# Moving the last layer-0 FFN-shift modulation product forward among the final RG-LRU inputs, with its weight load requested earlier

A Trainium2 kernel in raw Bass, reviewed for correctness before it was run.

## The reference

~~~python
import math, functools
import jax, jax.numpy as jnp
from jax import lax
import numpy as np
D_MODEL = 1024
BATCH = 1
SEQ = 128
DEPTH = 2
DEC_BATCH = 1
DEC_SEQ = 512
PAST_LEN = 128
GRID_W = 64
N_EVEN = (DEPTH + 1) // 2
N_ODD = DEPTH // 2
D_MIX = D_MODEL
D_A = D_MIX // 2
H_A = 4
DH_A = D_A // H_A
CHUNK = 128
D_RG = D_MIX // 2
H_RG = 8
BLK_RG = D_RG // H_RG
CONV_W = 4
RG_C = 8.0
HEAD_DIM = 64
N_HEADS = D_MIX // HEAD_DIM
N_KV = 4
GQA = N_HEADS // N_KV
WINDOW = 128
QBLK = 128
ROPE_BASE = 10000.0
D_FF = 4 * D_MODEL
N_MOD = 6
EPS = 1e-6
NEG_INF = -1e30
kernel_name = 'hybrid_dit_gmlp_rglru_swa_step'
def rmsnorm(x, g):
    xf = x.astype(jnp.float32)
    y = xf * lax.rsqrt(jnp.mean(xf * xf, axis=-1, keepdims=True) + EPS)
    return (y * g.astype(jnp.float32)).astype(x.dtype)
def modulate(x, shift, scale):
    return x * (1 + scale) + shift
def ada_params(cvec, w_mod, b_mod):
    m = jax.nn.silu(cvec) @ w_mod + b_mod
    return jnp.split(m[:, None, :], N_MOD, axis=-1)
def chunk_gmlp(u, v, g, ws, bs):
    B, T, _ = u.shape
    u = jax.nn.gelu(u)
    v = rmsnorm(jax.nn.gelu(v), g)
    vr = v.reshape(B, T // CHUNK, CHUNK, H_A, DH_A)
    mixed = jnp.einsum('hpq,bnqhd->bnphd', ws, vr) + bs.T[None, None, :, :, None]
    return u * mixed.reshape(B, T, D_A)
def dwconv(x, w, b, reverse):
    T = x.shape[1]
    pad = (0, CONV_W - 1) if reverse else (CONV_W - 1, 0)
    xp = jnp.pad(x, ((0, 0), pad, (0, 0)))
    out = b
    for k in range(CONV_W):
        out = out + xp[:, k:k + T] * w[k]
    return out
def _linear_combine(e1, e2):
    a1, b1 = e1
    a2, b2 = e2
    return a1 * a2, a2 * b1 + b2
def rglru_direction(xc, wa, ba, wi, bi, lam, h0, reverse):
    B, T, _ = xc.shape
    xf = xc.astype(jnp.float32)
    xb = xf.reshape(B, T, H_RG, BLK_RG)
    r = jax.nn.sigmoid(jnp.einsum('bthi,hij->bthj', xb, wa.astype(jnp.float32)).reshape(B, T, D_RG) + ba.astype(jnp.float32))
    ig = jax.nn.sigmoid(jnp.einsum('bthi,hij->bthj', xb, wi.astype(jnp.float32)).reshape(B, T, D_RG) + bi.astype(jnp.float32))
    log_a = RG_C * r * jax.nn.log_sigmoid(lam.astype(jnp.float32))
    a = jnp.exp(log_a)
    bterm = jnp.sqrt(-jnp.expm1(2.0 * log_a)) * (ig * xf)
    h0 = h0.astype(jnp.float32)
    if reverse:
        bterm = bterm.at[:, -1].add(a[:, -1] * h0)
    else:
        bterm = bterm.at[:, 0].add(a[:, 0] * h0)
    _, h = lax.associative_scan(_linear_combine, (a, bterm), reverse=reverse, axis=1)
    final = h[:, 0] if reverse else h[:, -1]
    return h, final
def rglru_mixer(xr, gate, h0, conv_w, conv_b, wa, ba, wi, bi, lam):
    hs, finals = [], []
    for d in range(2):
        xc = dwconv(xr, conv_w[d], conv_b[d], reverse=(d == 1))
        h, fin = rglru_direction(xc, wa[d], ba[d], wi[d], bi[d], lam[d], h0[:, d], reverse=(d == 1))
        hs.append(h)
        finals.append(fin)
    y = (hs[0] + hs[1]).astype(xr.dtype) * jax.nn.gelu(gate)
    return y, jnp.stack(finals, axis=1).astype(xr.dtype)
def even_mixer(h, h0, w_in, w_out, gm_g, gm_ws, gm_bs, conv_w, conv_b, wa, ba, wi, bi, lam):
    u, v, gate, xr = jnp.split(h @ w_in, [D_A, 2 * D_A, 2 * D_A + D_RG], axis=-1)
    ya = chunk_gmlp(u, v, gm_g, gm_ws, gm_bs)
    yb, fin = rglru_mixer(xr, gate, h0, conv_w, conv_b, wa, ba, wi, bi, lam)
    return jnp.concatenate([ya, yb], axis=-1) @ w_out, fin
def split_qkv(h, w_qkv):
    B, T, _ = h.shape
    qkv = h @ w_qkv
    kv_w = N_KV * HEAD_DIM
    q = qkv[..., :D_MIX].reshape(B, T, N_HEADS, HEAD_DIM)
    k = qkv[..., D_MIX:D_MIX + kv_w].reshape(B, T, N_KV, HEAD_DIM)
    v = qkv[..., D_MIX + kv_w:].reshape(B, T, N_KV, HEAD_DIM)
    return q, k, v
def rope_2d(x):
    T = x.shape[1]
    rows = T // GRID_W
    row = jnp.repeat(jnp.arange(rows), GRID_W, total_repeat_length=T)
    col = jnp.tile(jnp.arange(GRID_W), rows)
    nf = HEAD_DIM // 4
    inv = ROPE_BASE ** (-jnp.arange(nf, dtype=jnp.float32) / nf)
    def rot(xh, pos):
        ang = pos.astype(jnp.float32)[:, None] * inv[None, :]
        cos = jnp.cos(ang)[None, :, None, :]
        sin = jnp.sin(ang)[None, :, None, :]
        x1 = xh[..., :nf].astype(jnp.float32)
        x2 = xh[..., nf:].astype(jnp.float32)
        return jnp.concatenate([x1 * cos - x2 * sin, x2 * cos + x1 * sin], axis=-1)
    half = HEAD_DIM // 2
    out = jnp.concatenate([rot(x[..., :half], row), rot(x[..., half:], col)], axis=-1)
    return out.astype(x.dtype)
def context_attention(q, k, v, sink):
    B, T = q.shape[:2]
    qg = q.reshape(B, T, N_KV, GQA, HEAD_DIM)
    s = jnp.einsum('btkgd,bskd->bkgts', qg, k).astype(jnp.float32) * (HEAD_DIM ** -0.5)
    sk = jnp.broadcast_to(sink.astype(jnp.float32).reshape(1, N_KV, GQA, 1, 1), s.shape[:-1] + (1,))
    p = jax.nn.softmax(jnp.concatenate([s, sk], axis=-1), axis=-1)[..., :-1]
    o = jnp.einsum('bkgts,bskd->btkgd', p.astype(v.dtype), v)
    return o.reshape(B, T, D_MIX)
def latent_attention(q, k, v, kc, vc, sink):
    B, T = q.shape[:2]
    nb = T // QBLK
    P = kc.shape[1]
    L = 3 * QBLK
    qb = q.reshape(B, nb, QBLK, N_KV, GQA, HEAD_DIM)
    def band(t):
        tp = jnp.pad(t, ((0, 0), (QBLK, QBLK), (0, 0), (0, 0))).reshape(B, nb + 2, QBLK, N_KV, HEAD_DIM)
        return jnp.concatenate([tp[:, :-2], tp[:, 1:-1], tp[:, 2:]], axis=2)
    kw, vw = band(k), band(v)
    blk = jnp.arange(nb)[:, None, None]
    qpos = blk * QBLK + jnp.arange(QBLK)[None, :, None]
    kpos = (blk - 1) * QBLK + jnp.arange(L)[None, None, :]
    valid = (jnp.abs(kpos - qpos) <= WINDOW) & (kpos >= 0) & (kpos < T)
    scale = HEAD_DIM ** -0.5
    s_loc = jnp.einsum('bnqkgd,bnmkd->bnkgqm', qb, kw).astype(jnp.float32) * scale
    s_loc = jnp.where(valid[None, :, None, None], s_loc, NEG_INF)
    s_ctx = jnp.einsum('bnqkgd,bskd->bnkgqs', qb, kc).astype(jnp.float32) * scale
    sk = jnp.broadcast_to(sink.astype(jnp.float32).reshape(1, 1, N_KV, GQA, 1, 1), s_loc.shape[:-1] + (1,))
    p = jax.nn.softmax(jnp.concatenate([s_loc, s_ctx, sk], axis=-1), axis=-1)
    p_loc = p[..., :L].astype(v.dtype)
    p_ctx = p[..., L:L + P].astype(vc.dtype)
    o = jnp.einsum('bnkgqm,bnmkd->bnqkgd', p_loc, vw) + jnp.einsum('bnkgqs,bskd->bnqkgd', p_ctx, vc)
    return o.reshape(B, T, D_MIX)
def odd_mixer_context(h, w_qkv, w_out, sink):
    q, k, v = split_qkv(h, w_qkv)
    return context_attention(q, k, v, sink) @ w_out, k, v
def odd_mixer_latent(h, kc, vc, w_qkv, w_out, sink):
    q, k, v = split_qkv(h, w_qkv)
    q = rope_2d(q)
    k = rope_2d(k)
    return latent_attention(q, k, v, kc, vc, sink) @ w_out
def sq_relu_mlp(h, w1, w2):
    return jnp.square(jax.nn.relu(h @ w1)) @ w2
def setup_inputs(seed: int = 0) -> dict:
    key = jax.random.key(seed)
    ks = jax.random.split(key, 40)
    def nrm(k, shape, scale=1.0):
        return jax.random.normal(k, shape, jnp.float32) * scale
    def gain(k, shape):
        return 1.0 + 0.05 * jax.random.normal(k, shape, jnp.float32)
    a8 = jax.random.uniform(ks[26], (N_EVEN, 2, D_RG), jnp.float32, 0.9, 0.999)
    a = a8 ** (1.0 / RG_C)
    rg_lambda = jnp.log(a) - jnp.log1p(-a)
    return {
        'x_prompt': nrm(ks[0], (BATCH, SEQ, D_MODEL)),
        'x_sample': nrm(ks[1], (DEC_BATCH, DEC_SEQ, D_MODEL)),
        'c': nrm(ks[2], (DEC_BATCH, D_MODEL)),
        'state_rglru': nrm(ks[3], (DEC_BATCH, N_EVEN, 2, D_RG), 0.5),
        'cache_k': nrm(ks[4], (DEC_BATCH, N_ODD, PAST_LEN, N_KV, HEAD_DIM)),
        'cache_v': nrm(ks[5], (DEC_BATCH, N_ODD, PAST_LEN, N_KV, HEAD_DIM)),
        'c_ctx': nrm(ks[6], (D_MODEL,)),
        'w_mod': nrm(ks[7], (DEPTH, D_MODEL, N_MOD * D_MODEL), 0.5 * D_MODEL ** -0.5),
        'b_mod': nrm(ks[8], (DEPTH, N_MOD * D_MODEL), 0.02),
        'norm_mix_pre': gain(ks[9], (DEPTH, D_MODEL)),
        'norm_mix_post': gain(ks[10], (DEPTH, D_MODEL)),
        'norm_ffn_pre': gain(ks[11], (DEPTH, D_MODEL)),
        'norm_ffn_post': gain(ks[12], (DEPTH, D_MODEL)),
        'w_ffn_in': nrm(ks[13], (DEPTH, D_MODEL, D_FF), D_MODEL ** -0.5),
        'w_ffn_out': nrm(ks[14], (DEPTH, D_FF, D_MODEL), D_FF ** -0.5),
        'w_in_even': nrm(ks[15], (N_EVEN, D_MODEL, 2 * D_A + 2 * D_RG), D_MODEL ** -0.5),
        'w_out_even': nrm(ks[16], (N_EVEN, D_A + D_RG, D_MODEL), (D_A + D_RG) ** -0.5),
        'gmlp_norm': gain(ks[17], (N_EVEN, D_A)),
        'gmlp_ws': nrm(ks[18], (N_EVEN, H_A, CHUNK, CHUNK), CHUNK ** -0.5),
        'gmlp_bs': 1.0 + nrm(ks[19], (N_EVEN, H_A, CHUNK), 0.02),
        'rg_conv_w': nrm(ks[20], (N_EVEN, 2, CONV_W, D_RG), CONV_W ** -0.5),
        'rg_conv_b': nrm(ks[21], (N_EVEN, 2, D_RG), 0.02),
        'rg_wa': nrm(ks[22], (N_EVEN, 2, H_RG, BLK_RG, BLK_RG), BLK_RG ** -0.5),
        'rg_ba': nrm(ks[23], (N_EVEN, 2, D_RG), 0.02),
        'rg_wi': nrm(ks[24], (N_EVEN, 2, H_RG, BLK_RG, BLK_RG), BLK_RG ** -0.5),
        'rg_bi': nrm(ks[25], (N_EVEN, 2, D_RG), 0.02),
        'rg_lambda': rg_lambda,
        'w_qkv': nrm(ks[27], (N_ODD, D_MODEL, D_MIX + 2 * N_KV * HEAD_DIM), D_MODEL ** -0.5),
        'w_out_odd': nrm(ks[28], (N_ODD, D_MIX, D_MODEL), D_MIX ** -0.5),
        'attn_sink': nrm(ks[29], (N_ODD, N_HEADS), 0.5),
    }
def reference(x_prompt, x_sample, c, state_rglru, cache_k, cache_v, c_ctx, w_mod, b_mod,
              norm_mix_pre, norm_mix_post, norm_ffn_pre, norm_ffn_post, w_ffn_in, w_ffn_out,
              w_in_even, w_out_even, gmlp_norm, gmlp_ws, gmlp_bs, rg_conv_w, rg_conv_b,
              rg_wa, rg_ba, rg_wi, rg_bi, rg_lambda, w_qkv, w_out_odd, attn_sink):
    xp, xs = x_prompt, x_sample
    n_ctx = xp.shape[0]
    rg_states, ctx_keys, ctx_vals = [], [], []
    for layer in range(DEPTH):
        mod_p = ada_params(c_ctx[None, :], w_mod[layer], b_mod[layer])
        mod_s = ada_params(c, w_mod[layer], b_mod[layer])
        hp = modulate(rmsnorm(xp, norm_mix_pre[layer]), mod_p[0], mod_p[1])
        hs = modulate(rmsnorm(xs, norm_mix_pre[layer]), mod_s[0], mod_s[1])
        if layer % 2 == 0:
            e = layer // 2
            prm = (w_in_even[e], w_out_even[e], gmlp_norm[e], gmlp_ws[e], gmlp_bs[e],
                   rg_conv_w[e], rg_conv_b[e], rg_wa[e], rg_ba[e], rg_wi[e], rg_bi[e], rg_lambda[e])
            h0 = jnp.zeros((n_ctx, 2, D_RG), dtype=xp.dtype)
            yp, fin = even_mixer(hp, h0, *prm)
            ys, _ = even_mixer(hs, state_rglru[:, e], *prm)
            rg_states.append(fin)
        else:
            o = layer // 2
            yp, kc, vc = odd_mixer_context(hp, w_qkv[o], w_out_odd[o], attn_sink[o])
            ys = odd_mixer_latent(hs, cache_k[:, o], cache_v[:, o], w_qkv[o], w_out_odd[o], attn_sink[o])
            ctx_keys.append(kc)
            ctx_vals.append(vc)
        xp = xp + mod_p[2] * rmsnorm(yp, norm_mix_post[layer])
        xs = xs + mod_s[2] * rmsnorm(ys, norm_mix_post[layer])
        hp = modulate(rmsnorm(xp, norm_ffn_pre[layer]), mod_p[3], mod_p[4])
        hs = modulate(rmsnorm(xs, norm_ffn_pre[layer]), mod_s[3], mod_s[4])
        xp = xp + mod_p[5] * rmsnorm(sq_relu_mlp(hp, w_ffn_in[layer], w_ffn_out[layer]), norm_ffn_post[layer])
        xs = xs + mod_s[5] * rmsnorm(sq_relu_mlp(hs, w_ffn_in[layer], w_ffn_out[layer]), norm_ffn_post[layer])
    new_state_rglru = jnp.stack(rg_states, axis=1)
    new_cache_k = jnp.stack(ctx_keys, axis=1)
    new_cache_v = jnp.stack(ctx_vals, axis=1)
    return (xp, xs, new_state_rglru, new_cache_k, new_cache_v)
_drawn_inputs = setup_inputs
def setup_inputs(seed=0):
    import zlib
    import numpy as np
    out = dict(_drawn_inputs(seed))
    spreads = {}
    factors = {'norm_mix_post': 2.737,
     'norm_ffn_post': 2.807,
     'gmlp_norm': 8.0,
     'gmlp_bs': 8.0,
     'rg_ba': 8.0,
     'rg_bi': 7.614,
     'attn_sink': 8.0}
    for name, (base, spread) in spreads.items():
        noise = np.random.default_rng([zlib.crc32(name.encode()), seed]).standard_normal(out[name].shape)
        drawn = base * np.exp(spread * noise) if base else spread * noise
        out[name] = __import__('jax').numpy.asarray(drawn.astype(out[name].dtype))
    for name, factor in factors.items():
        out[name] = (out[name] * factor).astype(out[name].dtype)
    return out
~~~

## The kernel before

This version passed the check below.

Parts that the change does not touch are left out, as marked.

~~~python
from contextlib import ExitStack
import numpy as np
import concourse.bass as bass
from concourse import mybir
P = 128
D = 1024
KD = D // P
TT = 5
TOK = TT * P
LAT = 4
FF = 4 * D
FC = FF // 512
HD = 64
NKV = 4
N_MOD = 6
RAWN = 2
RING = 6
AS = 6
EPS = 1e-6
AWAY = {(0, 4, 1, 0): "h_first", (0, 4, 1, 1): "h_second", (1, 4, 0, 0): "y_first", (1, 4, 0, 1): "gates",
        (1, 4, 1, 1): "y_second"}
AWAY.update({(layer, c, half, kh): ("ff_first", "ff_second")[kh] for layer, c in ((0, 5), (1, 0), (1, 1), (1, 3), (1, 5))
             for half in (0, 1) for kh in (0, 1)})
HALF = TOK // 2
PAIRS = FF // 256
UNITS = 2 * RING
FFN_BLOCKS = 1 + (2 * 8 + (PAIRS - 2) * 11) // 2
G_MIX, G_FFN, CW, CB, BA, BI, LAM, ST, BS, NCOL = 0, 16, 32, 64, 72, 80, 88, 96, 104, 108
def schedule():
    loads, steps = [], []
    n = dict(block=0, a=0, b=0, m=0)
    def load(kind, **spec):
        blocks = 2 if kind in ("acols", "bcols") else 0
        if kind == "mod":
            spec["away"] = AWAY.get((spec["layer"], spec["c"], spec["half"], spec["kh"]))
        loads.append(dict(kind=kind, first=n["block"], blocks=blocks, m=n["m"], **spec))
        n["block"] += blocks
        return len(loads) - 1
    def step(kind, uses_a=0, uses_b=0, uses_m=0, frees=0, **spec):
        s = dict(kind=kind, a=n["a"], b=n["b"], m=n["m"], split=[], **spec)
        n["a"] += uses_a
        n["b"] += uses_b
        n["m"] += uses_m
        if frees:
            done = n.setdefault("freed", 0)
            s["split"] = list(range(done + RING, done + RING + frees))
            n["freed"] = done + frees
        s["frees"] = frees
        steps.append(s)
        return s
    pend = []
    def flush():
        if pend:
            kind, layer, c, half, k = pend.pop()
            step(kind, uses_m=1, layer=layer, c=c, half=half, n=k)
    cb, nread, nvec = [0], [0], [0]
    def mod_load(layer, c, half):
        ld = load("mod", layer=layer, c=c, half=half, kh=0, n=nread[0], vec=None)
        load("mod", layer=layer, c=c, half=half, kh=1, n=nread[0], vec=None)
        return ld
    def mod(layer, c, half, ld=None):
        flush()
        if ld is None:
            ld = mod_load(layer, c, half)
        step("mod", uses_m=1, layer=layer, c=c, half=half, ld=ld, n=cb[0])
        pend.append(("modfin", layer, c, half, cb[0]))
        cb[0] += 1
        nread[0] += 1
    def apair(what, tile, src, col, ld=None, kh=0):
        if ld is None:
            ld = load("acols", src=src, col=col)
        step("A", uses_a=2, frees=2, what=what, tile=tile, j=loads[ld]["first"], kh=kh)
    def bgroup(what, nb, t, j, ph=None):
        step("B", uses_b=1, frees=4 if t == TT - 1 else 0, what=what, nb=nb, t=t, j=j, ph=ph)
    def bhalf(src, nb, kh):
        return loads[load("bcols", src=src, col=512 * nb, kh=kh)]["first"]
    def bload(src, nb):
        j = bhalf(src, nb, 0)
        bhalf(src, nb, 1)
        return j
    tcount = [0]
    def P_(ph, t, parts=("post", "pre")):
        for part in parts:
            if (part == "post" and ph) or (part == "pre" and ph < 4):
                step(part, ph=ph, t=t, yb=n["b"] - 1)
                if part == "pre" and ph != 2 and (t < TT - 1 or not ph):
                    step("norm", ph=ph, t=t)
    def T_(ph, t, cut=True, groups=False):
        step("T", uses_m=0 if groups else 2, uses_b=2 if groups else 0, ph=ph, t=t, tm=n["m"], tb=n["b"] if groups else None, n=tcount[0])
        if cut:
            cut_()
    def turn_(ph, t):
        of = next(s for s in reversed(steps) if s["kind"] == "T" and s["t"] == t)
        step("turn", ph=ph, t=t, tm=of["tm"], tb=of["tb"])
    def cut_(t=None):
        of = next(s for s in reversed(steps) if s["kind"] == "T" and t in (None, s["t"]))
        step("cut", ph=of["ph"], t=of["t"], tm=of["tm"], tb=of["tb"], n=tcount[0])
        tcount[0] += 1 - of["ph"] % 2
    def normed(ph, t):
        behind = 3 if ph == 2 else 2
        early = ph == 2 and t == TT - 1
        if t >= behind:
            T_(ph, t - behind, cut=early)
            if ph % 2 and t < TT - 1:
                turn_(ph, t - behind)
        P_(ph, t, ("post",))
        if ph % 2 and t == TT - 1:
            turn_(ph, t - behind)
        elif t >= behind and not early:
            cut_()
        P_(ph, t, ("pre",))
        if ph == 2 and t:
            step("norm", ph=ph, t=t - 1)
    def gate_out(layer, c, half):
        step("gout", q=gate_no(layer, c, half))
    def gate_in(layer, c, half):
        step("gin", q=gate_no(layer, c, half), layer=layer, c=c, half=half)
    funits, nproduct = [], [0]
    def ffn(layer, fillers, ahead=None):
        fill = list(fillers)
        ph = 1 if layer == 0 else 3
        first_unit, done = 2 * n["block"], len(funits)
        n["block"] += FFN_BLOCKS
        last_out = [i for i, s in enumerate(steps) if s["kind"] == "B" and s["what"] == "wout" and s["ph"] == ph]
        w1_ld, w2_ld = {}, {}
        def w1_load(p):
            w1_ld[p] = load("w1s", layer=layer, p=p)
        def w2_load(p):
            w2_ld[p] = load("w2s", layer=layer, p=p)
        events = []
        def product(p, name):
            step("P", layer=layer, p=p, name=name, count=nproduct[0])
            nproduct[0] += 1
            events.append(len(steps) - 1)
        def group(p, q):
            step("g", uses_b=1, layer=layer, p=p, nh=q // TT, t=q % TT, by_dve=q < 3)
            events.append(len(steps) - 1)
        def direct(p, f, part):
            step("N", layer=layer, p=p, f=f, part=part)
            events.append(len(steps) - 1)
        w1_load(0)
        w1_load(1)
        w2_load(0)
        asked = fill[0] + (mod_load(*fill.pop(0)),)
        step("norm", ph=ph, t=TT - 1)
        last_norm = len(steps) - 1
        direct(0, 0, 0)
        T_(ph, TT - 2, cut=False, groups=True)
        turn_(ph, TT - 2)
        fourth_turn = len(steps) - 1
        cut_(TT - 3)
        direct(0, 1, 0)
        T_(ph, TT - 1, cut=False, groups=True)
        turn_(ph, TT - 1)
        cut_(TT - 2)
        cut_(TT - 1)
        direct(1, 0, 0)
        direct(1, 1, 0)
        step("comb", layer=layer, c=0)
        step("nsq", layer=layer)
        step("comb", layer=layer, c=1, rest=[(p, (f, 0)) for p in (0, 1) for f in (0, 1)])
        direct(0, 0, 1)
        step("comb", layer=layer, c=2)
        direct(0, 1, 1)
        w1_load(2)
        direct(1, 0, 1)
        direct(1, 1, 1)
        mod(*asked)
        step("comb1", layer=layer)
        for q in range(2 * TT):
            group(0, q)
            if q == 6:
                step("t1_low", layer=layer)
            if q == 7:
                flush()
        for p in range(1, PAIRS - 2):
            asked = fill[0] + (mod_load(*fill.pop(0)),) if fill else None
            w2_load(p)
            w1_load(p + 2)
            q = 0
            for name, ngroups in (("P1", 0), ("P6", 0), ("P2", 0), ("P5", 0), ("P7", 1), ("P4", 1), ("P3", 8)):
                product(p + 1, name)
                for _ in range(ngroups):
                    group(p, q)
                    q += 1
                    if q == 3 and asked:
                        mod(*asked)
                    elif q == 7:
                        flush()
# ... lines 190 to 196 left out
        w2_load(PAIRS - 1)
        assert not fill and not pend
        first = bhalf(*ahead, 0) if ahead else None
        for name in ("P1", "P6", "P2", "P5", "P7", "P4", "P3"):
# ... lines 201 to 237 left out
                    for kt in (0, 1):
                        for nh in (0, 1):
                            uses((p, kt, nh), e)
        def holder(k):
            return k - UNITS + (2 if k < 2 * UNITS - 2 else 0)
        place, before = {}, -3
        ring_order = [("w1", 0), ("w1", 1)] + [x for p in range(PAIRS - 2) for x in (("w2", p), ("w1", p + 2))] + \
            [("w2", PAIRS - 2), ("w2", PAIRS - 1)]
        of_load = lambda o: ("w1", o[0]) if len(o) == 2 else ("w2", o[0])
        NS = 8
        for k, o in enumerate(order):
            if k < 8:
                at = (-3, -2, -1, -0.5)[k // 2]
            elif k == 8:
                at = 4
            else:
                at = before if before < NS and (k < 2 or place[order[k - 2]] < before) else before + 1
                if k >= UNITS:
                    at = max(at, used[order[holder(k)]])
                r = ring_order.index(of_load(o))
                if r > 1:
                    freed = max(place[x] for x in place if of_load(x) == ring_order[r - 2])
                    at = max(at, freed + (4 if freed < NS else 6))
                if o[-1] in ("S4", "S3"):
                    cycle = NS + 2 * TT + 17 * (o[0] - 3)
                    at = max(at, cycle + 9 if o[0] > 2 else NS + 5)
                if o == (2, "S2"):
                    at = max(at, NS + 4)
                if o == (2, "S1"):
                    at = before
                if o[-1] in ("S2", "S3", "S4"):
                    at = max(at, place[o[0], {"S2": "A11", "S3": "A22", "S4": "A12"}[o[1]]] + 2)
            place[o] = before = min(at, len(events) - TT)
            assert place[o] < first_use[o], (o, place[o], first_use[o])
        index = lambda e: events[e] if e >= 0 else {-3: last_out[7], -2: last_out[8], -1: last_norm, -0.5: fourth_turn}[e]
        for k, o in enumerate(order):
            u = dict(layer=layer, slot=(first_unit + k + (2 if k >= UNITS else 0)) % UNITS, number=done + k, ld=w1_ld[o[0]] if len(o) == 2 else w2_ld[o[0]], of=o)
            if k >= UNITS:
                u["after"] = steps[events[used[order[holder(k)]]]]
            else:
                u["after"] = steps[last_out[TT - 1 if k < 4 else -1]]
            funits.append(u)
            steps[index(place[o])].setdefault("cast", []).append(u)
            if o[-1] in ("S2", "S3", "S4"):
                steps[index(place[o] - 1)].setdefault("add", []).append(u)
            if o[-1] == "S2":
                steps[index(place[o] - 2)].setdefault("add", []).append(dict(layer=layer, ld=u["ld"], of=(o[0], "S1")))
        by_name = {(u["layer"], *u["of"]): u for u in funits}
        for e, i in enumerate(events):
            s = steps[i]
            if s["kind"] == "P":
                s["unit"] = by_name[layer, s["p"], OPERANDS[s["name"]][0]]
                if s["name"] in OUTPUT:
                    late = {"P4": 1, "P3": 0}.get(s["name"], 2) if s["p"] == PAIRS - 1 else 2
                    steps[events[e + late]].setdefault("rest", []).append((s["p"], s["name"]))
            elif s["kind"] == "N":
                s["units"] = [by_name[layer, s["p"], f"A{s['f'] + 1}{k}"] for k in (1, 2)]
                if s["part"]:
                    steps[events[e + (1 if s["p"] == 0 else 9)]].setdefault("rest", []).append((s["p"], (s["f"], s["part"])))
            elif s["kind"] == "g":
                s["units"] = [by_name[layer, s["p"], kt, s["nh"]] for kt in (0, 1)]
            else:
                s["units"] = [[by_name[layer, p, kt, nh] for p in (PAIRS - 2, PAIRS - 1) for kt in (0, 1)] for nh in (0, 1)]
        return first
    for t in range(TT):
        P_(0, t)
    for t in range(3):
        step("xt", t=t)
    step("sheet", uses_m=1)
    mod(0, 0, 0)
    scale_ld = mod_load(0, 1, 0)
    ld = load("acols", src=("w_in",), col=1536)
    for t in range(3, TT):
        step("xt", t=t)
    steps[-1]["split"] = [0, 1]
    mod(0, 1, 0, scale_ld)
    flush()
    for f in range(4):
        step("h0", f=f)
    mod(0, 0, 1)
    step("A0", i=0, j=0)
    mod(0, 1, 1)
    flush()
    step("A0", i=1, j=0)
    for f in range(4, KD):
        step("h0", f=f)
    steps[-1]["split"] = [2, 3, 4, 5]
    apair("xr", 0, ("w_in",), 1536, ld, kh=1)
    step("lambda")
    apair("xr", 2, ("w_in",), 1536 + 256)
    def rg(tile, d):
        step("rg", uses_a=2, tile=tile, d=d)
    def root(tile):
        step("root", tile=tile)
    fill = [(0, 2, 0), (0, 2, 1), (0, 3, 0), (0, 3, 1)]
    after = {("v", 0): [(rg, 0, 0)], ("v", 1): [(rg, 0, 1), (mod, *fill[0])], ("v", 2): [(root, 0)], ("v", 4): [(rg, 1, 0)],
             ("u", 0): [(mod, *fill[1]), (rg, 1, 1), (step, "vroot")], ("u", 1): [(root, 1)], ("u", 2): [(rg, 2, 0), (mod, *fill[2])],
             ("u", 3): [(rg, 2, 1)], ("u", 4): [(root, 2)]}
    for what, nb in (("v", 1), ("u", 0)):
        j = bload(("w_in",), nb)
        for t in range(TT):
            bgroup(what, nb, t, j)
            if (what, t) == ("v", 0):
                step("wst", uses_m=1)
            for act_, *spec in after.get((what, t), []):
                act_(*spec)
            if (what, t) == ("u", 1):
                step("vnorm")
    ld = load("acols", src=("w_in",), col=1024)
    ld2 = load("acols", src=("w_in",), col=1024 + 256)
    j_out = bload(("w_out_even",), 0)
    apair("gate", 0, ("w_in",), 1024, ld)
    step("yb", tile=0, of=steps[-1]["a"])
    for d in (0, 1):
        rg(3, d)
    step("gmlp", uses_a=4)
    gate_out(0, 2, 0)
    gate_out(0, 2, 1)
    step("ybh", tile=0)
    flush()
    for t in (0, 1):
        step("ya", uses_m=1, t=t)
    apair("gate", 2, ("w_in",), 1024 + 256, ld2)
    gated = steps[-1]["a"]
    root(3)
    step("ybl", tile=0)
    step("yb", tile=2, of=gated)
    step("ybh", tile=2)
    gate_in(0, 2, 0)
    gate_in(0, 2, 1)
    step("ybl", tile=2)
    mod(*fill[3])
    for nb in (0, 1):
        j = bload(("w_out_even",), nb) if nb else j_out
        for t in range(TT):
            bgroup("wout", nb, t, j, ph=1)
            if nb == 0 and t + 2 < TT:
                step("ya", uses_m=1, t=t + 2)
            if nb == 0 and t in (1, 3):
                mod(0, 4, t // 2)
            if nb == 0 and t in (0, 4):
                flush()
            if nb:
                normed(1, t)
    j_kv = ffn(0, [(0, 5, 0), (0, 5, 1), (1, 0, 0), (1, 0, 1), (1, 1, 0), (1, 1, 1), (1, 3, 0), (1, 3, 1)], (("w_qkv",), 2))
    bhalf(("w_qkv",), 2, 1)
    j_first = bhalf(("w_qkv",), 0, 0)
    step("l1in")
    units = [(g, t) for t in range(TT) for g in range(NKV)]
    last = len(units) - 1
    def unit(kind, i, **uses):
        step(kind, n=i, g=units[i][0], t=units[i][1], **uses)
    def turn(i, kts):
        step("TR", uses_m=1 if i < NKV else 0, n=i, g=units[i][0], t=units[i][1],
             kts=[kt for kt in kts if kt < len(key_tiles(units[i][1]))])
    def around(i):
        unit("S", i, heads=(0, 1))
        unit("max", i, heads=(0, 1))
        if i:
            unit("sums", i - 1)
        if 2 < i <= 2 + NKV:
            unit("PV", i - 3, uses_m=1)
        if i > 1 + NKV:
            turn(i - 2, (0, 1))
        if i > 2 + NKV:
            unit("rest", i - 3)
        unit("S", i, heads=(2, 3))
        unit("exps", i, heads=(0, 1))
        if i < last:
            unit("Q", i + 1, uses_m=1)
        asked = n["m"] - 1
        unit("max", i, heads=(2,))
        if 2 < i <= 2 + NKV:
            unit("rest", i - 3)
        if i > 1:
            turn(i - 2, (2, 3) if i > 1 + NKV else (0,))
        if i < last:
            unit("queries", i + 1, u=asked)
        unit("max", i, heads=(3,))
        unit("exps", i, heads=(2, 3))
        if i > 1 + NKV:
            unit("PV", i - 2, uses_m=1)
    k_read = {}
    def keys_turned(t, group=None):
        k_read[t] = n["m"]
        step("kT", uses_m=1, t=t, group=group)
    for nb in (2, 0, 1):
        j = j_kv if nb == 2 else j_first if nb == 0 else bload(("w_qkv",), nb)
        if nb == 0:
            bhalf(("w_qkv",), 0, 1)
        for t in range(TT):
            bgroup("qkv", nb, t, j)
            group = n["b"] - 1
            if nb == 2 and t < 3:
                T_(2, TT - 3 + t)
            if nb == 2 and t == 0:
                step("norm", ph=2, t=TT - 1)
            if nb == 2 and t in (2, 3):
                mod(1, 4, t - 2)
            if nb == 2 and t == 4:
                flush()
            if nb == 2 and t > 1:
                keys_turned(t - 2, group - 2)
            if nb == 0 and t < 3:
                keys_turned(TT - 2 + t)
            if nb == 0 and t in (0, 1):
                mod(1, 2, t)
            if nb == 0 and t == 2:
                gate_out(1, 2, 0)
            if nb == 0 and t == 3:
                flush()
            if nb == 0 and t == 4:
                gate_out(1, 2, 1)
            between = nb == 1 and 0 < t < NKV
            if between:
                around(t)
            step("rope", nb=nb, t=t, group=group, pu=k_read[t - 2] if nb == 2 and t > 2 else None)
            if nb == 0 and t == 4:
                unit("Q", 0, uses_m=1)
                unit("queries", 0, u=n["m"] - 1)
            if nb == 1 and t == 0:
                around(0)
        if nb == 2:
            step("kvout", group=group - t)
    for i in range(NKV, last + 1):
        around(i)
    def wout(nb, t, j, **spec):
        bgroup("wout", nb, t, j, ph=3)
        steps[-1].update(spec)
    j0 = bload(("w_out_odd",), 0)
    wout(0, 0, j0, pt=True)
    unit("sums", last)
    turn(last - 1, range(4))
    unit("rest", last - 2)
    wout(0, 1, j0, pt=True)
    turn(last, range(4))
    for i in (last - 1, last):
        unit("PV", i, uses_m=1)
        unit("rest", i)
    for nb in (0, 1):
        j = bload(("w_out_odd",), nb) if nb else j0
# ... lines 479 to 485 left out
    ffn(1, [(1, 5, 0), (1, 5, 1)])
    mod_step = {ld: i for i, s in enumerate(steps) if s["kind"] == "mod" for ld in (s["ld"], s["ld"] + 1)}
    ring = [i for i, ld in enumerate(loads) if not ld.get("away")]
    owner = {ld["first"] + b: i for i, ld in enumerate(loads) for b in range(ld["blocks"])}
    pending = [(i, j) for i, s in enumerate(steps) for j in s["split"] if j in owner]
    nused = 0
# ... lines 492 to 506 left out
    fourth_out = [i for i, s in enumerate(steps) if s["kind"] == "B" and s["what"] == "wout"][3]
    last_inputs = [i for i, s in enumerate(steps) if s["kind"] == "rg"][-1]
    for i, j in pending:
        rank = [b for w, b in pending if w == i].index(j)
# ... lines 511 to 517 left out
        if steps[i]["kind"] == "B" and steps[i]["what"] == "wout" and steps[i]["nb"] and rank < 2:
            place = next(k for k in range(i, len(steps)) if steps[k]["kind"] == "cut" and steps[k]["t"] == TT - 1)
        at = max([at, place] + [mod_step[ld] for ld in ring[max(0, ring.index(owner[j]) - 9):max(0, ring.index(owner[j]) - (0 if loads[owner[j] - 1].get("away") else 1))] if ld in mod_step])
        steps[at]["split"].append((j, steps[i]))
        if at == i and i in groups and rank < 2 and steps[i]["what"] != "u":
            steps[i]["soon"][j] = steps[i]["used"] + rank + 1
    return loads, steps, funits
OPERANDS = {"P1": ("A11", "B11"), "P2": ("A12", "B21"), "P3": ("S4", "B22"), "P4": ("A22", "T4"), "P5": ("S1", "T1"),
            "P6": ("S2", "T2"), "P7": ("S3", "T3")}
OUTPUT = {"P2": (0, 0), "P7": (1, 1), "P4": (1, 0), "P3": (0, 1)}
# ... lines 528 to 539 left out
def hybrid_step(nc, A):
    f32, f32r, bf16 = mybir.dt.float32, mybir.dt.float32r, mybir.dt.bfloat16
    ALU, ACT, AX = mybir.AluOpType, mybir.ActivationFunctionType, mybir.AxisListType
    LOADS, STEPS, FUNITS = schedule()
    ctx = ExitStack()
    with ctx:
        def sb(name, shape, dt=f32):
            return ctx.enter_context(nc.sbuf_tensor(name, shape, dt))
        def alias(name, shape, dt=f32):
            with nc.sbuf_tensor(name, shape, dt) as t:
                return t
        def sem(name):
            return ctx.enter_context(nc.semaphore(name))
        XT = alias("XT", [P, TT * D], f32r)
        XTF = alias("XTF", [P, TT * D])
        X = sb("X", [P, TT, D])
        EARLY_H = alias("EARLY_H", [P, 2 * KD * TOK])
        HH = sb("HH", [P, KD, TOK], f32r)
        HL = sb("HL", [P, KD, TOK], f32r)
        WHF = alias("WHF", [P, RING * 1024])
        WHU = alias("WHU", [P, UNITS, 512], f32r)
        WH = sb("WH", [P, RING, 1024], f32r)
        WLU = alias("WLU", [P, UNITS, 512], f32r)
        WL = sb("WL", [P, RING, 1024], f32r)
        RAW = sb("RAW", [P, RAWN, 2048])
        MX = alias("MX", [P, 2 * AS * TOK])
        MXR = alias("MXR", [P, 2 * AS * TOK], f32r)
        AH = sb("AH", [P, AS, TOK], f32r)
        AL = sb("AL", [P, AS, TOK], f32r)
        ACCR = alias("ACCR", [P, TT, D], f32r)
        ACC = sb("ACC", [P, TT, D])
        GG = sb("GG", [P, 4, D])
        QS = alias("QS", [P, 2, 512], f32r)
        HFR = alias("HFR", [P, 4 * HALF], f32r)
        HFF = alias("HFF", [P, 4 * HALF])
        HF = sb("HF", [P, KD, P])
        Q2B = sb("Q2B", [P, 512])
        PART = sb("PART", [P, 512])
        GC = sb("GC", [P, 8, 2, 4])
        GCB = sb("GCB", [P, 2, 2, 2, 4])
        GCN = sb("GCN", [P, 2, 2, 2, 4])
        IDN = sb("IDN", [P, P])
        CC = sb("CC", [P, 2, KD])
        CSG = sb("CSG", [P, 2, KD])
        CL = sb("CL", [P, KD, 32])
        MODC = sb("MODC", [P, 2, 4, KD, 2])
        PC = sb("PC", [P, NCOL])
        BC = sb("BC", [P, 2, N_MOD * KD])
        STAT = sb("STAT", [P, TT, 6])
        YSQ = sb("YSQ", [P, TT, 2])
        EPSC = sb("EPSC", [P, 1])
        LG = sb("LG", [P, 4, 8])
        NCL = sb("NCL", [P, 8])
        NS = sb("NS", [P, 8])
        SV = sb("SV", [P, TT, 3])
        AST = sb("AST", [P, 2, 6, 4])
        SINK = sb("SINK", [P, 16])
        NSINK = sb("NSINK", [P, 16])
        ONES = sb("ONES", [P, 32])
        PS = ctx.enter_context(nc.psum_tensor("PS", [P, 8, 512], f32))
        PSF = PS[:, :, :].rearrange("p b n -> p (b n)")
        U = ACC[:, :, 0:512]
        V = ACC[:, :, 512:1024]
        XR = MX[:, 0:2560].rearrange("p (j n) -> p j n", j=4)
        GT = MX[:, 2560:5120].rearrange("p (j n) -> p j n", j=4)
        BD = MX[:, 5120:7168].rearrange("p (w d j n) -> p w d j n", w=2, d=2, j=4)
        GMN = MX[:, 7168:7680]
        YBH, YBL = (MXR[:, c:c + 2560].rearrange("p (j n) -> p j n", j=4) for c in (0, 2560))
        YAH, YAL = ACCR[:, :, 512:1024], MXR[:, 5120:7680].rearrange("p (t n) -> p t n", t=TT)
        GGF = GG[:, :, :].rearrange("p v n -> p (v n)")
        RG = [GGF[:, i * TOK:(i + 1) * TOK] for i in range(6)]
        RR, II, TH = RG[0:2], RG[2:4], RG[4:6]
        WST, WSR = HF[:, 0:4, :], HF[:, 4:8, :]
        SHEET, SHEET2 = HF[0:NCOL, 0, :], HF[0:2 * N_MOD * KD, 1, :]
        KH = AH[:, :, :].rearrange("p s n -> p (s n)")[:, 0:3072].rearrange("p (g n) -> p g n", g=NKV)
        KL = AL[:, :, :].rearrange("p s n -> p (s n)")[:, 0:3072].rearrange("p (g n) -> p g n", g=NKV)
        QK2 = GGF[:, 0:512]
        ROPE = GGF[:, 512:1024].rearrange("p (w t n) -> p w t n", w=2, t=LAT)
        KTOK = GGF[:, 1024:2048].rearrange("p (s n) -> p s n", s=4)
        Q2 = [PART[:, :], Q2B[:, :]]
        Z = GGF.rearrange("p (u h n) -> p u h n", u=2, h=4)
        XCR = alias("XCR", [P, 2 * TOK], f32r)
        XCB = sb("XCB", [P, 2 * TOK])
        XC = [XCB[:, i * TOK:(i + 1) * TOK] for i in range(2)]
        YG = XCB[:, 0:D]
        MASK = XCB[:, 0:896]
        FH = MXR[:, 0:4 * TOK].rearrange("p (s n) -> p s n", s=4)
        FL = MXR[:, 4 * TOK:8 * TOK].rearrange("p (s n) -> p s n", s=4)
        FZ = MX[:, 4 * TOK:8 * TOK].rearrange("p (s n) -> p s n", s=4)
        def quarter(v):
            return v.rearrange("p (k n) -> p k n", k=4)
        LATE = slice(HALF, TOK)
        HLF = EARLY_H[:, KD * TOK:2 * KD * TOK].rearrange("p (k n) -> p k n", k=KD)
        SHI = {"T1": HH[:, 0:4, LATE], "T2": quarter(XT[:, 0:4 * HALF]), "T3": quarter(XCR[:, :]), "T4": quarter(XT[:, 8 * HALF:12 * HALF])}
        SLO = {"T1": HL[:, 0:4, LATE], "T2": quarter(XT[:, 4 * HALF:8 * HALF]), "T3": quarter(HFR[:, :]), "T4": quarter(XT[:, 12 * HALF:16 * HALF])}
        SRAW = {"T1": quarter(GGF[:, 2048:2048 + 4 * HALF]), "T2": quarter(XTF[:, 4 * HALF:8 * HALF]), "T3": quarter(HFF[:, :]),
              "T4": quarter(XTF[:, 12 * HALF:16 * HALF])}
        MOVING = {"B11": (HH[:, 0:4, 0:HALF], HL[:, 0:4, 0:HALF]), "B21": (HH[:, 4:8, 0:HALF], HL[:, 4:8, 0:HALF]),
                  "B22": (HH[:, 4:8, LATE], HL[:, 4:8, LATE]), **{name: (SHI[name], SLO[name]) for name in SHI}}
        PAIR_COLS = (slice(0, 64), slice(64, 192), slice(192, HALF))
        PAIR_TILES = ((0, 2), (0, 1, 3), (1, 2, 4))
        ACCF = ACC.rearrange("p t n -> p (t n)")
# ... lines 642 to 657 left out
        PT_LOAD = next(i for i, ld in enumerate(LOADS) if ld.get("src") == ("w_out_odd",)) + 1
        LAST = TT * NKV - 1
# ... lines 660 to 672 left out
        HALF_H = KD * TOK // 2
        EARLY = {2: MX[:, 0:2048], 3: MX[:, 2048:4096], 4: GGF[:, 0:2048],
                 5: EARLY_H[:, HALF_H:HALF_H + 2048], 6: EARLY_H[:, 3 * HALF_H:3 * HALF_H + 2048],
                 7: GGF[:, 2048:4096]}
        PLACES = dict(h_first=EARLY_H[:, 0:2048], h_second=EARLY_H[:, HALF_H:HALF_H + 2048], gates=GGF[:, 2048:4096],
# ... lines 678 to 680 left out
        RAW_NO = {ld: r for r, ld in enumerate(i for i in range(len(LOADS)) if i not in EARLY)}
        RAW_LD = sorted(RAW_NO)
        FF_LOADS = [[i for i, ld in enumerate(LOADS) if ld.get("away") == place] for place in ("ff_first", "ff_second")]
# ... lines 684 to 745 left out
        FFN_FIRST = [next(i for i, ld in enumerate(LOADS) if ld["kind"] == "w1s" and ld["layer"] == layer) for layer in (0, 1)]
        BASES = [min(u["number"] for u in FUNITS if u["layer"] == layer) for layer in (0, 1)]
        def nth(j):
            return j - FFN_BLOCKS * sum(j >= first + FFN_BLOCKS for first in FFN_AT)
        FFN_AT = [LOADS[i]["first"] - FFN_BLOCKS for i in FFN_FIRST]
        PRODUCTS = {(s["layer"], s["p"], s["name"]): s["count"] + 1 for s in STEPS if s["kind"] == "P"}
        NUMBER = {(u["layer"], *u["of"]): u["number"] for u in FUNITS}
        LAST_UNIT = {}
        for u in FUNITS:
            LAST_UNIT[u["ld"]] = max(LAST_UNIT.get(u["ld"], 0), u["number"] + 1)
        ADDS = {}
# ... lines 757 to 759 left out
        GROUP_B = {(s["layer"], s["p"]): s["b"] for s in STEPS if s["kind"] == "g"}
        RESTS = {}
# ... lines 762 to 764 left out
        TURNS = {(s["ph"], s["t"]): s for s in STEPS if s["kind"] == "T"}
        LAST_TURNS = {s["t"]: s["m"] + 1 for s in STEPS if s["kind"] == "T" and s["ph"] == 2}
        LAST_GATES = [s["a"] + 1 for s in STEPS if s["kind"] == "A" and s["what"] == "gate"][-1]
        LAST_OUT = [[s["b"] for s in STEPS if s["kind"] == "B" and s["what"] == "wout" and s["ph"] == ph][-1] for ph in (1, 3)]
        FIRST_OUT = next(s["b"] for s in STEPS if s["kind"] == "B" and s["what"] == "wout")
        EARLY_OUT = [s["b"] for s in STEPS if s.get("pt")]
        CHUNK_B = [s["b"] + 1 for s in STEPS if s["kind"] == "G2" and s["t"] == TT - 1]
        PV_M = [s["m"] for s in STEPS if s["kind"] == "PV"]
        KT_M = [s["m"] for s in STEPS if s["kind"] == "kT"][-1]
        SHEET_M = [s["m"] for s in STEPS if s["kind"] == "sheet"][0]
        PART_M = [s["m"] for s in STEPS if s["kind"] == "modfin"]
        MOD_M = [s["m"] for s in STEPS if s["kind"] == "mod"]
        FFN_MODS = [[s["m"] for s in STEPS if s["kind"] == "mod" and LOADS[s["ld"]].get("away") == "ff_first" and
                     (s["layer"], s["c"]) in (((0, 5), (1, 0), (1, 1), (1, 3)), ((1, 5),))[layer]] for layer in (0, 1)]
        YA_M = [s["m"] for s in STEPS if s["kind"] == "ya"]
        Q_M = [s["m"] for s in STEPS if s["kind"] == "Q"]
        TR_M = [s["m"] for s in STEPS if s["kind"] == "TR" and s["n"] < NKV]
        GATE_PART = [s["m"] for s in STEPS if s["kind"] == "modfin" and (s["layer"], s["c"]) == (1, 2)][-1]
        QKV_B = [s["b"] for s in STEPS if s["kind"] == "B" and s["what"] == "qkv"][-1]
# ... lines 784 to 789 left out
        OUT_LATE = LOADS[PT_LOAD + 1]["first"] % RING
        assert OUT_LATE + 2 <= RING
        ZX = WHF[:, 1024 * OUT_LATE:1024 * OUT_LATE + 2048].rearrange("p (h n) -> p h n", h=4)
# ... lines 793 to 853 left out
        DIRECTS = {(s["layer"], s["p"], s["f"], s["part"]): i + 1 for i, s in enumerate(s for s in STEPS if s["kind"] == "N")}
        BLOCK_LOAD = {}
# ... lines 856 to 866 left out
        def dram_view(ld):
            k = ld["kind"]
            if k == "mod":
                w = A["w_mod"][ld["layer"]].rearrange("(p k) n -> p k n", k=KD)
                c0 = ld["c"] * D + ld["half"] * 512
# ... lines 872 to 884 left out
        def raw_dst(i, ld):
            k = {"mod": 4, "w2s": 2, "w1s": KD, "acols": KD, "bcols": 4}[ld["kind"]]
            return raw(i).rearrange("p (k n) -> p k n", k=k)
        def a_bank(a):
# ... lines 889 to 908 left out
        DIRECT = (slice(0, 2 * P), slice(2 * P, TOK))
        NP = PAIRS - 2
# ... lines 911 to 922 left out
        XD = nc.dram_tensor("xd", (TT, P, D), f32).ap()
        GATES = [nc.dram_tensor(f"gates{q}", (2, 512), f32).ap() for q in range(8)]
        block = ctx.enter_context(nc.Block())
        @block.sync
        def _(sp):
# ... lines 928 to 930 left out
            for i, ld in enumerate(LOADS):
# ... lines 932 to 962 left out
                if RAW_NO[i] >= RAWN:
                    old = LOADS[RAW_LD[RAW_NO[i] - RAWN]]
                    if old["kind"] in ("w1s", "w2s"):
                        sp.wait_ge(u_lo, LAST_UNIT[RAW_LD[RAW_NO[i] - RAWN]])
                    elif old["kind"] == "mod" and old["kh"] == 0:
                        sp.wait_ge(mod_read, old["n"] + 1)
                    elif old["kind"] == "mod":
                        upto(sp, m_ready, old["m"])
                    else:
# ... lines 972 to 996 left out
        def _(act):
# ... lines 998 to 1062 left out
            for s in STEPS:
# ... lines 1064 to 1215 left out
                elif k == "ybh":
                    for tile in (s["tile"], s["tile"] + 1):
                        act.wait_ge(yb_made, tile + 1)
                        nc.scalar.copy(YBH[:, tile, :], GT[:, tile, :]).then_inc(yb_hi, 1)
                elif k == "rg":
                    j, d = s["tile"], s["d"]
                    if j and d == 0:
# ... lines 1223 to 1385 left out
        def _(dve):
            own = [0]
            V_ = nc.vector
# ... lines 1389 to 1439 left out
            for s in STEPS:
# ... lines 1441 to 1446 left out
                elif k == "lambda":
# ... lines 1448 to 1464 left out
                    V_.tensor_scalar(NCL[:, :], acc, -0.5, None, ALU.mult).then_inc(lam_ready, 1)
                elif k == "mod":
                    u = s["m"]
                    dve.wait_ge(m_ready[u % 2], u // 2 + 1)
# ... lines 1469 to 1619 left out
                elif k == "ybl":
                    for tile in (s["tile"], s["tile"] + 1):
                        dve.wait_ge(yb_hi, tile + 1)
                        V_.tensor_tensor(YBL[:, tile, :], GT[:, tile, :], YBH[:, tile, :].bitcast(f32), ALU.subtract).then_inc(yb_lo, 1)
                elif k == "rg":
                    j, d = s["tile"], s["d"]
                    upto(dve, a_free, s["a"] + 1)
# ... lines 1627 to 1783 left out
        def _(pe):
            MM = nc.tensor.matmul
            TR = nc.tensor.transpose
# ... lines 1787 to 1800 left out
            RANGE = ((0, 256), (256, TOK))
# ... lines 1802 to 1810 left out
            for s in STEPS:
                k = s["kind"]
                if k == "sheet":
# ... lines 1814 to 1819 left out
                    TR(m_bank(u)[:, P:P + nb], SHEET2, IDN[0:nb, 0:nb]).then_inc(m_ready[u % 2], 1)
                elif k == "mod":
                    u = s["m"]
                    m_acquire(u)
# ... lines 1824 to 1960 left out
                elif k == "g":
# ... lines 1962 to 1969 left out
                    ins.then_inc(b_ready[b % 2], 1)
                elif k == "rg":
                    j, d = s["tile"], s["d"]
                    if j == 0 and d == 0:
# ... lines 1974 to 2153 left out
_W = ["x_prompt", "x_sample", "c", "cache_k", "cache_v", "c_ctx", "w_mod", "b_mod", "norm_mix_post", "norm_ffn_post",
# ... lines 2155 to 2173 left out
def kernel(**inputs):
# ... lines 2175 to 2184 left out
    A = {n: nc.dram_tensor(f"in_{n}", a.shape, mybir.dt.from_np(a.dtype), kind="ExternalInput").ap() for n, a in arrays.items()}
    for n, shape in outs.items():
        A[n] = nc.dram_tensor(f"out_{n}", shape, mybir.dt.float32, kind="ExternalOutput").ap()
# ... lines 2188 to 2193 left out
~~~

## The change

The second half of the layer-0 FFN shift, `(0, 3, 1)`, used to be computed after the gated mixer output was split, just before the output projection. The change requests its two weight halves right after the first gate load, and runs its product between `rg(3, 0)` and `rg(3, 1)`. Its finishing step then falls at the existing `flush()`, which shortens the chain in front of the output projection. Because load and product are now separated by another use of the modulation banks, `mod` records the product's own bank number in both of its loads.

~~~diff
--- before.py
+++ after.py
@@ -61,8 +61,9 @@
     def mod(layer, c, half, ld=None):
         flush()
         if ld is None:
             ld = mod_load(layer, c, half)
+        loads[ld]["m"] = loads[ld + 1]["m"] = n["m"]
         step("mod", uses_m=1, layer=layer, c=c, half=half, ld=ld, n=cb[0])
         pend.append(("modfin", layer, c, half, cb[0]))
         cb[0] += 1
         nread[0] += 1
@@ -343,14 +344,16 @@
                 act_(*spec)
             if (what, t) == ("u", 1):
                 step("vnorm")
     ld = load("acols", src=("w_in",), col=1024)
+    shift_ld = mod_load(*fill[3])
     ld2 = load("acols", src=("w_in",), col=1024 + 256)
     j_out = bload(("w_out_even",), 0)
     apair("gate", 0, ("w_in",), 1024, ld)
     step("yb", tile=0, of=steps[-1]["a"])
-    for d in (0, 1):
-        rg(3, d)
+    rg(3, 0)
+    mod(*fill[3], shift_ld)
+    rg(3, 1)
     step("gmlp", uses_a=4)
     gate_out(0, 2, 0)
     gate_out(0, 2, 1)
     step("ybh", tile=0)
@@ -365,9 +368,8 @@
     step("ybh", tile=2)
     gate_in(0, 2, 0)
     gate_in(0, 2, 1)
     step("ybl", tile=2)
-    mod(*fill[3])
     for nb in (0, 1):
         j = bload(("w_out_even",), nb) if nb else j_out
         for t in range(TT):
             bgroup("wout", nb, t, j, ph=1)
~~~

## The check

The check is the build for the chip, then a run in the instruction-level simulator with its race detector on. The run must end, and the outputs must be finite and agree with the reference within bounds. The ways it can end:

A. it passes
B. a data race: two accesses to the same memory (SBUF, PSUM or DRAM) that nothing orders, a PSUM bank conflict among them
C. a semaphore race: a wait that different increments can meet, or an increment or clear that is not ordered with a wait and can change what the wait sees
D. deadlock or hang: instructions wait on each other for ever, whether the build finds the cycle, the simulator stops, or the run times out
E. NaN or inf turns up in an output or on the way
F. wrong values: finite, but they differ from the reference by more than the check allows
G. a read of memory that was never written or still holds another tile's data, or an access out of bounds
H. the build refuses the kernel: no space, an operand or instruction that the hardware rules do not allow, or a check of the builder such as low-precision accumulation
I. the chip stops the program with an error

## The review, before the run

**RAW ring, the riskiest part.** `RAWN = 2`, and `(0,3,1)` is not in `AWAY`, so its halves take ring places. Write f2 and f3 for the products `(0,3,0)` and `(0,3,1)`. The new order is f2k0, f2k1, `ld`, f3k0, f3k1, `ld2`, j0, j1, then the loads of `(0,4,0)`.
- f3k0 waits for f2k1, which the f2 product reads at `("u", 2)`.
- f3k1 waits for the split of `ld`, which is placed no earlier than that same product.
- `ld2` waits for `mod_read` of f3k0.
- j0 waits for `m_ready` of f3.
- j1 waits for the split of `ld2`.

Every wait points to an earlier step or to the f3 product itself.

**Bank number used to free f3k1.** SP runs `upto(sp, m_ready, old["m"])`. Let f2 use m = k. At the early load `n["m"]` is k+1, but `mod` flushes f2's `modfin` first, which takes k+1, so f3 uses k+2. The load-time value would free the buffer one use too early. `loads[ld]["m"] = loads[ld + 1]["m"] = n["m"]` comes after `flush()`, so it stores k+2. In `ffn` no m is used and nothing is pending between request and product, so those values stay the same. `scale_ld` moves from 2 to 3, its true number.

**Read count.** `n=nread[0]` is taken at load time. No other `mod` runs between `mod_load(*fill[3])` and its product, so `mod_read >= n+1` still names f3.

**Splits against loads (deadlock).**
- Blocks are `ld` 12–13, `ld2` 14–15 and `j_out` 16–19. Blocks 14–17 were released by the last `u` group and 18–19 by the first gate pair.
- Casting 14 at the last `u` group would hang. The `at = max([at, place] + [mod_step[ld] ...])` line covers `ring[r-9:r-1]`. For `ld2` that includes f3k0 at r-2, and for j0 and j1 both halves. All six therefore land at or after the f3 step.
- Consumers come later: `apair("gate", 2, ...)` and the output projection.
- Blocks 20–21 still wait for the `(0,4,0)` product, so the order stays monotone.
- Ring slots 2–5 were freed by `u`, and slots 0–1 by the first gate pair.

**Modulation banks.** The old order was modfin f2 k+1, ya0 k+2, ya1 k+3, f3 k+4, ya2 k+5, modfin f3 k+6. The new order is modfin f2 k+1, f3 k+2, modfin f3 k+3, ya0 k+4, ya1 k+5, ya2 k+6. ya3 is k+7 and `(0,4,0)` is k+8 in both, so later turns keep their numbers. The visible tables (`YA_M`, `PART_M`, `MOD_M`) are rebuilt from `STEPS`.

**PART.** It now holds f3 from the new product to the `flush()` after `ybh`. Before, f2's partial lived there from `("u", 2)` to that same flush, across `gmlp` and both gate outputs. The new live range lies inside one already shown safe. The flush at output group t = 0 becomes empty, which `if pend:` permits.

**Gates.** `(0,2,1)` is finished by the flush that precedes f2, so `gate_out(0, 2, 1)` is unaffected. `gate_in` keeps its place after the last use of the `RG` scratch.

**Reuse of BD by YAL.** The `ya` transposes still follow `rg(3, 1)` on PE.

**Products among rg steps.** f2 already stands between `rg(2,0)` and `rg(2,1)` with splits attached. The new spot has the same pattern.

**Numerics and shapes.** These are unchanged; the order of `cb` is also the same.

**Least trust:** the omitted code that computes `place`, and the omitted head of SP's loop. A wait there tied to a particular load could close a cycle. The `max` over `mod_step` makes the first unlikely, and nothing visible suggests the second.

Chances: A 86%, B 4%, C 2%, D 4%, E 0.5%, F 2%, G 0.5%, H 0.5%, I 0.5%.

Forecast: A

## The result

The version passed the check.

## An earlier try

An earlier version of this change failed with a data race:

~~~text
RaceCondition: Single-core race (core 0)
WRITE(RAW) without proper synchronization with prior op READ(RAW) which is PE instruction #691, but this WRITE is only synchronized with PE instructions through #690. The current op is SDMA packets on HWDGE queue of SP (qSPDynamicHW) engines 0,1,2,3,4,5,6,7,8,9,10,11,12,13,14,15 (#29 on engine 0).
Prior Instruction I-8701 :  PE Matmult wait:S[raw_in0]>=144 out=[dt.float32@PS_set+3072:[[4096, 32], [1, 512]]] in=[dt.float32@RAW_set:[[4096, 128], [1, 512]], dt.float32@CL_set+128:[[256, 128], [1, 32]]] start_tensor_calc=False stop_tensor_calc=True tile_size=(128, 32) tile_position=(0, 0) 
Current Instruction I-98 :  SP DMACopy wait:S[m_ready1]>=8 out=[dt.float32@RAW_set:[[4096, 128], [512, 4], [1, 512]]] in=[dt.float32@in_w_out_even_set:[[1024, 128], [131072, 4], [1, 512]]] queue=qSPDynamicHW mode=Copy oob_is_err=True cce_op=AluOpType.bypass single_packet=False ant_dge_precooked=True  update:S[raw_in0]+=16
~~~

From that version to this one:

~~~diff
--- before.py
+++ after.py
@@ -56,18 +56,19 @@
     cb, nread, nvec = [0], [0], [0]
     def mod_load(layer, c, half):
         ld = load("mod", layer=layer, c=c, half=half, kh=0, n=nread[0], vec=None)
         load("mod", layer=layer, c=c, half=half, kh=1, n=nread[0], vec=None)
         return ld
     def mod(layer, c, half, ld=None):
         flush()
         if ld is None:
             ld = mod_load(layer, c, half)
+        loads[ld]["m"] = loads[ld + 1]["m"] = n["m"]
         step("mod", uses_m=1, layer=layer, c=c, half=half, ld=ld, n=cb[0])
         pend.append(("modfin", layer, c, half, cb[0]))
         cb[0] += 1
         nread[0] += 1
     def apair(what, tile, src, col, ld=None, kh=0):
         if ld is None:
             ld = load("acols", src=src, col=col)
         step("A", uses_a=2, frees=2, what=what, tile=tile, j=loads[ld]["first"], kh=kh)
     def bgroup(what, nb, t, j, ph=None):
~~~

## Which parts matter

Each of these was run through the same check:

- the change without its part at lines 65 to 65 (from `step("mod", uses_m=1, layer=layer, c=c, half=half, ld=ld, n=cb[0])`) of the kernel before: failed with a data race ("RaceCondition: Single-core race (core 0) / WRITE(RAW) without proper synchronization with prior op READ(RAW) which is PE instruction #691, but this WRITE is only synchronized with PE instructions through #690. The current op is SDMA packets on HWDGE queue of SP (qSPDynamicHW) engines 0,1,2,3,4,5,6,7,8,9,10,11,12,13,14,15 (#29 on engine 0). / Prior Instruction I-8701 :  PE Matmult wait:S[raw_in0]>=144 out=[dt.float32@PS_set+3072:[[4096, 32], [1, 512]]] in=[dt.float32@RAW_set:[[4096, 128], [1, 512]], dt.float32@CL_set+128:[[256, 128], [1, 32]]] start_tenso")
- the change without its part at lines 351 to 352 (from `for d in (0, 1):`) of the kernel before: deadlocked ("DeadlockException: Deadlock detected! / simulate(): machine quiescent with 33 timeline(s) still parked — deadlock: /   core 0 I-3626: parked on SemWait { wait: SyncWait { sync_type: semaphore, id: 137, ant_name: Some("w_hi"), wait_mode: sem_ge_imm, wait_value: Some(15), wait_reg: None }, receive_overhead_ns: 35 }")

## Why

The change separates the request of the `(0, 3, 1)` halves from their product. Call the products f2, for `(0, 3, 0)`, and f3, for `(0, 3, 1)`. Three things must then stay true.

**The number that frees the second half.** From f2 on, the RAW ring runs f2k0, f2k1, `ld`, f3k0, f3k1, `ld2`, j0, j1, where j0 and j1 are the halves of `j_out`. With `RAWN = 2`, j0 overwrites f3k1. SP frees that place with `upto(sp, m_ready, old["m"])`.

The modulation uses up to there count as follows:
- The sheet is 0. The first four products with their finishes take 1 to 8, and `wst` takes 9.
- `fill[0]` is 10 with finish 11, and `fill[1]` is 12 with finish 13.
- f2 is 14. Its finish is 15, because `mod` calls `flush()` first, so f3 is 16.

At `shift_ld = mod_load(*fill[3])` the counter still stands at 15. That value gives `m_ready[1] >= 15 // 2 + 1 = 8`, which f2's finish already meets. The right wait is `m_ready[0] >= 9`. The line `loads[ld]["m"] = loads[ld + 1]["m"] = n["m"]`, placed after `flush()`, stores 16.

The earlier try lacked only that line, and the run without it failed in the same way. The racing copy is `in_w_out_even_set` into `RAW_set` with `wait:S[m_ready1]>=8`, against a matmul that reads `RAW_set`. The number agrees with the count above.

The report says the copy is ordered only through PE #690. That fits `mod_read` for f3's first half, which `ld2` waits for earlier in SP's stream. This last point is inferred, because the PE lines are left out.

Setting the value in `mod` also changes `scale_ld`, from 2 to 3. Those are loads 2 and 3, which `EARLY` puts in `MX` outside the RAW ring. This would explain why the old kernel passed with the smaller number.

**A requested half must be consumed before the ring moves on.** `ld2` overwrites f3k0 and waits for `mod_read` at `old["n"] + 1`. Only f3 should meet that wait.

In the run without lines 351 to 352 the f3 product is gone, while its loads and the deletion of the late `mod(*fill[3])` remain. In step order the gate pair on `ld2` comes first, and the `(0, 4, 0)` product comes later, inside the output groups. `nread` was not raised, so that later product is the first that could meet the wait for `ld2`. The gate pair needs block 14, the first block of `ld2`, so it waits for something behind it.

The run parks on `w_hi` with value 15, which is block 14 plus one. The message names neither the engine nor SP's wait, so the rest of the cycle is read from the code.

**Casts must not be placed in front of the product.** The last `u` group releases blocks 14 to 17, well before f3. The `mod_step[ld]` term in `at = max(...)` moves them. For `ld2` the slice ends at f3k0, and for j0 and j1 it holds both halves. No run removed this term. A slip there would let a cast wait for a load that waits for f3, but that is not run.

**What moved without harm.** ya0, ya1 and ya2 take uses 18, 19 and 20. ya3 stays 21 and `(0, 4, 0)` stays 22. PART's new live range ends at the same `flush()` after `ybh`.

**What the evidence does not settle.** Only two parts were left out, one at a time. The computation of `place`, the bank-release waits on DVE and the reader of PART are in omitted lines. The pass covers them, but the text shown does not explain them.

## On a chip

No chip run is shown, so the order seen in the simulator and any gain in speed are not confirmed there. The code waits on a counter per RAW place, such as `raw_in0`, which fits the Trainium skill's DMA page: it asks for one semaphore per buffer in flight and counts the data as landed only at the full increment.

## The review in hindsight

The forecast was right. The deciding step was the paragraph on the number that frees f3k1: "The load-time value would free the buffer one use too early." It saw that `mod` flushes f2's finish before taking its own number, and that the new assignment stands after `flush()`. The earlier try and the run without that line fail at exactly this buffer, with the copy of j0.

The review left the number as k. Counted out, k is 14, which gives 15 against 16 and predicts the printed wait `m_ready1>=8`.

It also closed the deadlock side. It read that `ld2` waits for `mod_read` of f3k0, then checked with the ring slice that block 14 is cast no earlier than the product. The run without the product parks on `w_hi` 15, which is that block.

Its check that the `ffn` requests keep their old values also holds, since no modulation use falls between request and product there. No real flaw shows. The place it trusted least, the omitted code for `place`, was a fair choice, and the pass does not explain that code further.

## What to carry to other kernels

When a load is requested earlier than its use, look for every number recorded at the request and ask whether anything can take a number in between, such as a pending finishing step. A value that is one too small can free the buffer before its last reader, and the wait is still met. In a ring, also check that each requested entry has its consumer ahead of everything that needs the next refill, because a request without its product can stop the kernel, as it did here.
